# A change to a kernel

A Trainium2 kernel in Tile. Each change is traced through the code before it is run; then its result is given, and at the end why.

## The inputs

From the reference program:

~~~python
D_MODEL = 1024
BATCH = 1
SEQ = 512
DEPTH = 2
CHUNK = 64
Q_BLOCK = 128
PLE_DIM = 256
MIX_WIDTH = D_MODEL // 2
POOL_WINDOWS = (2, 4, 8, 16)
POOL_GROUPS = len(POOL_WINDOWS)
POOL_GROUP_DIM = MIX_WIDTH // POOL_GROUPS
CONV_WIDTH = 3
ATTN_HEADS = 4
ATTN_HEAD_DIM = MIX_WIDTH // (2 * ATTN_HEADS)
ATTN_V_DIM = 2 * ATTN_HEAD_DIM
ATTN_QK_WIDTH = ATTN_HEADS * 2 * ATTN_HEAD_DIM
ATTN_V_WIDTH = ATTN_HEADS * ATTN_V_DIM
N_BRANCHES = 3
D_IN = 4 * MIX_WIDTH + 2 * ATTN_QK_WIDTH + ATTN_V_WIDTH + N_BRANCHES * D_MODEL
D_FF = 4 * D_MODEL
EPS = 1e-6
NEG_INF = -1e30
DEPTH_2 = 1
ROPE_THETA = 500000.0
NEG = -1e30
MLA_HEADS = 8
MLA_NOPE = 64
MLA_ROPE = 32
MLA_QK = MLA_NOPE + MLA_ROPE
MLA_V = 64
MLA_Q_LORA = 768
MLA_KV_LORA = 256
NSA_HEADS = 8
NSA_KV_GROUPS = 2
NSA_REP = NSA_HEADS // NSA_KV_GROUPS
NSA_HEAD = 64
NSA_ROT = NSA_HEAD // 4
CMP_LEN = 32
CMP_STRIDE = 16
CMP_HIDDEN = 256
SEL_LEN = 64
SEL_TOP = 8
SEL_Q_BLOCK = 64
WINDOW = 256
N_NSA_BRANCH = 3
N_BRANCH = 2
def setup_inputs(seed=0):
    out = dict(first_inputs(seed))
    for name, value in second_inputs(seed + 1).items():
        if name != "x":
            out[name + "_2"] = value
    return out
def setup_inputs(seed=0):
    import zlib
    import numpy as np
    out = dict(_drawn_inputs(seed))
    spreads = {}
    factors = {'lam_q1': 6.374,
     'lam_q2': 4.282,
     'norm_ple_g': 3.674,
     'ada_b_2': 7.103,
     'norm1_gain_2': 8.0,
     'mla_q_a_gain_2': 8.0,
     'mla_w_q_b_2': 7.754,
     'mla_kv_a_gain_2': 22.473,
     'mla_q_gain_2': 8.0,
     'mla_k_gain_2': 8.0,
     'nsa_q_gain_2': 8.0,
     'nsa_kc_gain_2': 8.0,
     'nsa_ks_gain_2': 35.486,
     'nsa_kw_gain_2': 30.709,
     'cmp_pos_k_2': 8.0,
     'cmp_w1_k_2': 8.0,
     'cmp_w2_k_2': 8.0,
     'cmp_pos_v_2': 8.0,
     'cmp_w1_v_2': 4.433,
     'cmp_w2_v_2': 3.607,
     'norm2_gain_2': 8.0}
    for name, (base, spread) in spreads.items():
        noise = np.random.default_rng([zlib.crc32(name.encode()), seed]).standard_normal(out[name].shape)
        drawn = base * np.exp(spread * noise) if base else spread * noise
        out[name] = __import__('jax').numpy.asarray(drawn.astype(out[name].dtype))
    for name, factor in factors.items():
        out[name] = (out[name] * factor).astype(out[name].dtype)
    return out
~~~

## The kernel

This version passes the check below. Parts that the changes do not touch are left out, as marked.

~~~python
import math
from contextlib import ExitStack
import concourse.bass as bass
import concourse.tile as tile
from concourse import mybir
from concourse._compat import with_exitstack
F32 = mybir.dt.float32
F32R = mybir.dt.float32r
I32 = mybir.dt.int32
AF = mybir.ActivationFunctionType
ALU = mybir.AluOpType
AX = mybir.AxisListType
PSUM = bass.MemoryType.PSUM
EPS = 1e-6
NEG = -1e30
T = 512
NT = 4
KD = 8
UC = 1024
C1 = [("g_mix", 8), ("g_mlp", 8), ("g_ple", 8), ("pool_s", 4), ("conv", 12), ("qg", 1), ("kg", 1), ("sub", 1)]
C2 = [("n1", 8), ("n2", 8), ("qa", 6), ("kva", 2), ("mq", 1), ("mk", 1), ("nq", 1), ("ks", 1), ("kw", 1), ("ada_b", 48)]
ROWS = [("mq_r", 32), ("mk_r", 32), ("ga", 96), ("gb", 96), ("kc_r", 64), ("pos_k", 32), ("pos_v", 32)]
CONST = [("ident", 128), ("causal", 128), ("window", 128), ("chunk", 128), ("cmpm", 128), ("rowok", 1), ("cnt", 16), ("sel", 256), ("inv", 24)]
def _offsets(spec, base=0):
    out = {}
    for n, w in spec:
        out[n] = (base, w)
        base += w
    return out, base
@with_exitstack
def model_kernel(ctx: ExitStack, tc: tile.TileContext, d: dict, out: bass.AP):
    nc = tc.nc
    pe, act, dve, pool, sp = nc.tensor, nc.scalar, nc.vector, nc.gpsimd, nc.sync
    cp = ctx.enter_context(tc.tile_pool(name="cp", bufs=1))
    qp = ctx.enter_context(tc.tile_pool(name="qp", bufs=2))
    wp = ctx.enter_context(tc.tile_pool(name="wp", bufs=2))
    tp = ctx.enter_context(tc.tile_pool(name="tp", bufs=2))
    sm = ctx.enter_context(tc.tile_pool(name="sm", bufs=4))
    dram = ctx.enter_context(tc.tile_pool(name="dram", bufs=1, space=bass.MemoryType.DRAM))
    ps = ctx.enter_context(tc.tile_pool(name="ps", bufs=2, space=PSUM))
    QB = {"u": 4, "qk": 4, "v": 2, "yc": 2, "yab": 2, "m": 2}
    def quad(tag, dt=F32R, name=None):
        return qp.tile([128, 4, T], dt, tag=tag, bufs=QB[tag], name=name or f"q_{tag}")
    def tmp(w=528, name="tmp"):
        return tp.tile([128, 528], F32, tag="tmp", bufs=5, name=name)
    def small(w, name="s"):
        return sm.tile([128, w], F32, tag=f"s{w}", bufs=6, name=f"{name}{w}")
    def acc(name="acc"):
        return ps.tile([128, T], F32, tag="acc", bufs=3, name=name)
    def psT(name="T"):
        return ps.tile([128, T], F32, tag="T", bufs=2, name=name)
    def psS(name="S"):
        return ps.tile([128, T], F32, tag="S", bufs=2, name=name)
    def psP(name="P"):
        return ps.tile([128, T], F32, tag="P", bufs=1, name=name)
    def f(ap):
        return ap.bitcast(F32)
    co, ncst = _offsets(CONST)
    cst = cp.tile([128, ncst], F32, name="cst")
    sp.dma_start(cst, d["cst"])
    def C(n):
        return cst[:, co[n][0] : co[n][0] + co[n][1]]
    c1o, n1 = _offsets(C1)
    c2o, n2 = _offsets(C2)
    cols = cp.tile([128, 2 * n1 + n2], F32, name="cols")
    sp.dma_start(cols, d["cols"])
    def col(layer, n, j=0, w=1):
        if layer < 2:
            b = layer * n1 + c1o[n][0] + j
        else:
            b = 2 * n1 + c2o[n][0] + j
        return cols[:, b : b + w]
    ro, nrow = _offsets(ROWS)
    rows = cp.tile([128, nrow], F32, name="rows")
    sp.dma_start(rows, d["rows"])
    def row(n):
        return rows[:, ro[n][0] : ro[n][0] + ro[n][1]]
    ident = C("ident")
    mk = cp.tile([128, 4, 128], F32R, name="mk")
    act.activation(mk, cst[:, 0:512].rearrange("p (a b) -> p a b", a=4), AF.Copy)
    identR, causalR, windowR, chunkR = (mk[:, i, :] for i in range(4))
    h = []
    def load_h(src):
        q = [quad("m", F32, name=f"h{j}") for j in range(2)]
        h[:] = [q[k // 4][:, k % 4, :] for k in range(KD)]
        for k in range(KD):
            sp.dma_start(h[k], src[k])
    load_h(d["xT"])
    home = [d["xT"]] + [dram.tile([KD, 128, T], F32, name=f"hd{j}") for j in range(2)]
    class W:
        def __init__(self, src, ncols):
            self.p = []
            for a in range(0, ncols, UC):
                w = min(UC, ncols - a)
                raw = wp.tile([128, UC], F32, tag="raw", bufs=3, name="raw")
                sp.dma_start(raw[:, :w], src[:, a : a + w])
                hi = wp.tile([128, UC], F32R, tag="whi", bufs=2, name="whi")
                lo = wp.tile([128, UC], F32R, tag="wlo", bufs=2, name="wlo")
                act.activation(hi[:, :w], raw[:, :w], AF.Copy)
                dve.tensor_sub(lo[:, :w], raw[:, :w], f(hi)[:, :w])
                self.p.append((hi, lo))
        def hi(self, a, w):
            return self.p[a // UC][0][:, a % UC : a % UC + w]
        def lo(self, a, w):
            return self.p[a // UC][1][:, a % UC : a % UC + w]
    def fm(out_ps, w, base, kts, hs, ls, start=True, stop=True):
        n = len(kts)
        for j, k in enumerate(kts):
            a = w.hi(base + j * 128, 128)
            pe.matmul(out_ps, a, hs(k), start=start and j == 0, stop=False)
            pe.matmul(out_ps, a, ls(k), start=False, stop=False)
        for j, k in enumerate(kts):
            pe.matmul(out_ps, w.lo(base + j * 128, 128), hs(k), start=False, stop=stop and j == n - 1)
    def tm(units, per, width, nk, hs, ls):
        o = [acc(), acc(), acc(), psP()]
        k = 0
        for src in units:
            w = W(src, per * width)
            for a in range(per):
                for t in range(NT):
                    s = slice(t * 128, t * 128 + 128)
                    pe.matmul(o[t][:, :width], hs(k)[:, s], w.hi(a * width, width), start=k == 0, stop=False)
                    pe.matmul(o[t][:, :width], hs(k)[:, s], w.lo(a * width, width), start=False, stop=False)
                    pe.matmul(o[t][:, :width], ls(k)[:, s], w.hi(a * width, width), start=False, stop=k == nk - 1)
                k += 1
        return o
    def split(hi, lo, src, scale=None):
        if scale is None:
            act.activation(hi, src, AF.Copy)
            dve.tensor_sub(lo, src, f(hi))
        else:
            act.activation(hi, src, AF.Copy, scale=scale)
            dve.scalar_tensor_tensor(out=lo, in0=src, scalar=scale, in1=f(hi), op0=ALU.mult, op1=ALU.subtract)
    def rsqrt(ss, w, inv_n, p=128):
        a = small(w, "ra")[:p]
        dve.tensor_scalar(a, ss, inv_n, EPS, op0=ALU.mult, op1=ALU.add)
        y = small(w, "ry")[:p]
        u = small(w, "ru")[:p]
        dve.tensor_scalar(u.bitcast(I32), a.bitcast(I32), 1, None, op0=ALU.logical_shift_right)
        dve.tensor_scalar(y.bitcast(I32), u.bitcast(I32), -1.0, float(0x5F3759DF), op0=ALU.mult, op1=ALU.add)
        for _ in range(3):
            dve.scalar_tensor_tensor(out=u, in0=y, scalar=-0.5, in1=y, op0=ALU.mult, op1=ALU.mult)
            dve.tensor_mul(u, u, a)
            dve.scalar_tensor_tensor(out=y, in0=u, scalar=1.5, in1=y, op0=ALU.add, op1=ALU.mult)
        return y
    def sumsq_step(box, src, first):
        if first:
            box.append(tp.tile([128, T], F32, tag="ss", bufs=1, name="ss"))
            act.activation(box[0], src, AF.Square)
        else:
            q = tmp()[:, :T]
            act.activation(q, src, AF.Square)
            dve.tensor_add(box[0], box[0], q)
    def tok_cols(box, inv_n, p_rows=128):
        t = psT()
        for j in range(NT):
            pe.transpose(t[:, j * 128 : j * 128 + 128], box[0][:, j * 128 : j * 128 + 128], ident)
        ss = small(4)
        dve.tensor_reduce(ss, t.rearrange("p (a b) -> p a b", a=NT), axis=AX.X, op=ALU.add)
        return rsqrt(ss, 4, inv_n)
    def tok_bcast(rc):
        t = psT()
        for j in range(NT):
            pe.transpose(t[:, j * 128 : j * 128 + 128], rc[:, j : j + 1].to_broadcast([128, 128]), ident)
        R = tp.tile([128, T], F32, tag="R", bufs=1, name="R")
        act.activation(R, t, AF.Copy)
        return R
    class Norm:
        def __init__(self, layer, gname):
            self.layer, self.g = layer, gname
            self.q = [quad("u", name=f"u{j}") for j in range(4)]
            self.box = []
        def hs(self, k):
            return self.q[k // 4][:, k % 4, :]
        def ls(self, k):
            return self.q[2 + k // 4][:, k % 4, :]
        def step(self, k):
            split(self.hs(k), self.ls(k), h[k], col(self.layer, self.g, k))
            sumsq_step(self.box, h[k], k == 0)
        def finish(self):
            self.rc = tok_cols(self.box, 1.0 / 1024)
            self.R = tok_bcast(self.rc)
    ang = cp.tile([128, 5, 24], F32, name="ang")
    posi = cp.tile([128, 5], I32, name="posi")
    sp.dma_start(posi, d["pos"])
    posf = cp.tile([128, 5], F32, name="posf")
    dve.tensor_copy(posf, posi)
    for j in range(5):
        dve.tensor_scalar(ang[:, j, :], C("inv"), posf[:, j : j + 1], None, op0=ALU.mult)
    turn = cp.tile([128, 5, 24], F32, name="turn")
    BIG = 12582912.0
# ... lines 192 to 197 left out
    for cw in (CW1, CW2, CW3):
        dve.scalar_tensor_tensor(out=ang, in0=turn, scalar=-cw, in1=ang, op0=ALU.mult, op1=ALU.add)
    dve.tensor_scalar(ang, ang, 3.1415925, -3.1415925, op0=ALU.min, op1=ALU.max)
    cosT = cp.tile([128, 5, 24], F32, name="cosT")
    sinT = cp.tile([128, 5, 24], F32, name="sinT")
    act.activation(sinT, ang, AF.Sin)
    act.activation(ang, ang, AF.Abs)
    dve.tensor_scalar(ang, ang, -1.0, math.pi / 2, op0=ALU.mult, op1=ALU.add)
    act.activation(cosT, ang, AF.Sin)
    mod = cp.tile([128, 48], F32, name="mod")
    ctile = cp.tile([128, 1024], F32, name="ctile")
    sp.dma_start(ctile, d["c"])
    ct2 = wp.tile([128, UC], F32, tag="raw", bufs=3, name="ct2")
    act.activation(ct2[:, :1024], ctile, AF.Tanh, scale=0.5)
    dve.scalar_tensor_tensor(out=ctile, in0=ct2[:, :1024], scalar=1.0, in1=ctile, op0=ALU.add, op1=ALU.mult)
    dve.tensor_scalar(ctile, ctile, 0.5, None, op0=ALU.mult)
    ada_left = list(range(48))
    def ada_step(n=1):
        for _ in range(min(n, len(ada_left))):
            j = ada_left.pop(0)
            w = wp.tile([128, UC], F32, tag="raw", bufs=3, name="adaw")
            sp.dma_start(w[:, :1024], d["ada"][j])
            dve.scalar_tensor_tensor(
                out=w[:, :1024], in0=w[:, :1024], scalar=1.0, in1=ctile, op0=ALU.mult, op1=ALU.mult,
                accum_out=mod[:, j : j + 1],
            )
    def softmax_part(S, nk, E, sums, off=0):
        m = small(1, "mx")
        dve.tensor_reduce(m, S[:, off:nk], axis=AX.X, op=ALU.max, negate=True)
        act.activation(E[:, off:nk], S[:, off:nk], AF.Exp, bias=m, accum_out=sums)
    def newE():
        return tp.tile([128, T], F32, tag="E", bufs=3, name="E")
    def transposed(E, lo_k, nk):
        t = psT()
        for b in range(lo_k, nk):
            s = slice(b * 128, b * 128 + 128)
            pe.transpose(t[:, s], E[:, s], ident)
        ah = tp.tile([128, T], F32R, tag="ath", bufs=2, name="ath")
        al = tp.tile([128, T], F32R, tag="atl", bufs=2, name="atl")
        s = slice(lo_k * 128, nk * 128)
        split(ah[:, s], al[:, s], t[:, s])
        return ah, al
    norm = Norm(0, "g_mix")
    for k in range(KD):
        norm.step(k)
    for L in range(2):
        lam_init = 0.8 - 0.6 * math.exp(-0.3 * L)
        norm.finish()
        u, R, rc = norm, norm.R, norm.rc
        lamt = tmp()[:, :256]
        sp.dma_start(lamt, d["lam"][L])
        lv = lamt.rearrange("p (a b c) -> p a b c", a=2, b=2)
        lp = tmp()[:, :128].rearrange("p (a c) -> p a c", a=2)
# ... lines 251 to 254 left out
        lam = cp.tile([128, 1], F32, name=f"lam{L}")
        dve.tensor_sub(lam, le[:, 0:1], le[:, 1:2])
        dve.tensor_scalar(lam, lam, lam_init, None, op0=ALU.add)
        qg8 = cp.tile([128, 1], F32, name=f"qg8{L}")
        dve.tensor_scalar(qg8, col(L, "qg"), 0.125, None, op0=ALU.mult)
        subg = cp.tile([128, 1], F32, name=f"subg{L}")
        dve.tensor_scalar(subg, col(L, "sub"), 1.0 - lam_init, None, op0=ALU.mult)
        qk = {}
        for ci, nm in enumerate("qk"):
            o = tm([d["qkv"][L, ci, j] for j in range(4)], 2, 512, 8, u.hs, u.ls)
            th, tl = quad("qk", name=nm + "h"), quad("qk", name=nm + "l")
            g = qg8 if nm == "q" else col(L, "kg")
            for t in range(NT):
                z = tmp()[:, :T]
                q = tmp()[:, :T]
                act.activation(q, o[t], AF.Square, scale=rc[:, t : t + 1])
                act.activation(z, o[t], AF.Copy, scale=rc[:, t : t + 1])
                ss = small(8)
                dve.tensor_reduce(ss, q.rearrange("p (a b) -> p a b", a=8), axis=AX.X, op=ALU.add)
                rs = rsqrt(ss, 8, 1.0 / 64)
                zv = z.rearrange("p (a b) -> p a b", a=8)
                dve.tensor_tensor(out=zv, in0=zv, in1=rs.unsqueeze(2).to_broadcast([128, 8, 64]), op=ALU.mult)
                tt = psT()
                for hh in range(4):
# ... lines 279 to 285 left out
        for t in range(NT):
            split(vh[:, t, :], vl[:, t, :], o[t], rc[:, t : t + 1])
        ych, ycl = quad("yc", name="ych"), quad("yc", name="ycl")
        for i in range(NT):
            nk = (i + 1) * 128
            qs = slice(i * 128, i * 128 + 128)
            o = psP()
            for hh in range(4):
                sums = small(2, "sums")
                Es = []
                for b in range(2):
                    r = slice(64 * b, 64 * b + 64)
                    S = psS()
                    pe.matmul(S[:, :nk], qh[r, hh, qs], kh[r, hh, :nk], start=True, stop=False)
                    pe.matmul(S[:, :nk], qh[r, hh, qs], kl[r, hh, :nk], start=False, stop=False)
                    pe.matmul(S[:, :nk], ql[r, hh, qs], kh[r, hh, :nk], start=False, stop=False)
                    pe.matmul(S[:, qs], identR, chunkR, start=False, stop=True)
                    E = newE()
                    softmax_part(S, nk, E, sums[:, b : b + 1])
# ... lines 305 to 312 left out
                ah, al = transposed(Es[0], 0, i + 1)
                ov = o[:, hh * 128 : hh * 128 + 128]
                for b in range(i + 1):
                    ks = slice(b * 128, b * 128 + 128)
                    vs = slice(hh * 128, hh * 128 + 128)
                    pe.matmul(ov, ah[:, ks], vh[:, b, vs], start=b == 0, stop=False)
                    pe.matmul(ov, ah[:, ks], vl[:, b, vs], start=False, stop=False)
                    pe.matmul(ov, al[:, ks], vh[:, b, vs], start=False, stop=b == i)
            q = tmp()[:, :T]
            act.activation(q, o, AF.Square)
# ... lines 323 to 326 left out
            dve.tensor_tensor(
                out=y.rearrange("p (a b) -> p a b", a=4), in0=o.rearrange("p (a b) -> p a b", a=4),
                in1=rs.unsqueeze(2).to_broadcast([128, 4, 128]), op=ALU.mult,
            )
            tt = psT()
            for hh in range(4):
                pe.transpose(tt[:, hh * 128 : hh * 128 + 128], y[:, hh * 128 : hh * 128 + 128], ident)
            split(ych[:, :, qs], ycl[:, :, qs], tt.rearrange("p (a b) -> p a b", a=4), subg)
        def proj(n):
            w = W(d["wfm"][L, n], 1024)
            o = acc()
            fm(o, w, 0, range(8), u.hs, u.ls)
            return o
        yah, yal = quad("yab", name="yah"), quad("yab", name="yal")
        pw = W(d["pw"][L], 512)
        for g, win in enumerate((2, 4, 8, 16)):
            o = proj(g)
            a = tmp()
            pool.memset(a[:, :16], 0.0)
            dve.tensor_mul(a[:, 16:], o, R)
            cur, width = a, 1
            while width < win:
                nxt = tmp()
                dve.tensor_add(nxt[:, 2 * width - 1 :], cur[:, 2 * width - 1 :], cur[:, width - 1 : 528 - width])
                cur, width = nxt, 2 * width
            fix = small(16, "fix")
            dve.tensor_mul(fix[:, :win], cur[:, 16 : 16 + win], C("cnt")[:, :win])
            dve.tensor_sub(fix[:, :win], fix[:, :win], a[:, 16 : 16 + win])
            dve.scalar_tensor_tensor(out=cur[:, 16:], in0=cur[:, 16:], scalar=1.0 / win, in1=a[:, 16:], op0=ALU.mult, op1=ALU.subtract)
            dve.tensor_copy(cur[:, 16 : 16 + win], fix[:, :win])
            ph = tp.tile([128, T], F32R, tag="ath", bufs=2, name="ph")
            pl = tp.tile([128, T], F32R, tag="atl", bufs=2, name="pl")
            split(ph, pl, cur[:, 16:])
            o2 = acc()
            pe.matmul(o2, pw.hi(g * 128, 128), ph, start=True, stop=False)
            pe.matmul(o2, pw.hi(g * 128, 128), pl, start=False, stop=False)
            pe.matmul(o2, pw.lo(g * 128, 128), ph, start=False, stop=True)
            split(yah[:, g, :], yal[:, g, :], o2, col(L, "pool_s", g))
        m = [quad("m", F32, name=f"m{j}") for j in range(2)]
        def branch(bi, yh, yl, last):
            for n2_ in range(4):
                gates = []
                for a in range(2):
                    n = 2 * n2_ + a
                    o = proj(16 + bi * 8 + n)
                    z = tp.tile([128, T], F32, tag="gate", bufs=2, name="gate")
                    dve.tensor_mul(z, o, R)
                    act.activation(z, z, AF.Tanh, scale=0.5)
                    gates.append(z)
                w = W(d["wbr"][L, bi, n2_], 1024)
                for a in range(2):
                    n = 2 * n2_ + a
                    o = acc()
                    fm(o, w, a * 512, range(4), lambda k: yh[:, k, :], lambda k: yl[:, k, :])
                    mv = m[n // 4][:, n % 4, :]
                    if bi == 0:
                        dve.scalar_tensor_tensor(out=mv, in0=gates[a], scalar=1.0, in1=o, op0=ALU.add, op1=ALU.mult)
                    else:
                        dve.scalar_tensor_tensor(out=gates[a], in0=gates[a], scalar=1.0, in1=o, op0=ALU.add, op1=ALU.mult)
                        dve.tensor_add(mv, mv, gates[a])
                    if last:
                        split(mq[n // 4][:, n % 4, :], mq[2 + n // 4][:, n % 4, :], mv, 0.5)
        branch(0, yah, yal, False)
        ybh, ybl = quad("yab", name="ybh"), quad("yab", name="ybl")
        for g in range(4):
# ... lines 392 to 396 left out
            z = tmp()
            pool.memset(z[:, :2], 0.0)
            dve.tensor_mul(z[:, 2 : 2 + T], z1[:, :T], R)
            y = tmp()[:, :T]
            act.activation(y, z[:, 2 : 2 + T], AF.Copy, scale=col(L, "conv", 2 * 4 + g))
            dve.scalar_tensor_tensor(out=y, in0=z[:, 1 : 1 + T], scalar=col(L, "conv", 4 + g), in1=y, op0=ALU.mult, op1=ALU.add)
            dve.scalar_tensor_tensor(out=y, in0=z[:, 0:T], scalar=col(L, "conv", g), in1=y, op0=ALU.mult, op1=ALU.add)
            ob = proj(8 + g)
            dve.tensor_mul(y, y, R)
            dve.tensor_mul(y, y, ob)
            split(ybh[:, g, :], ybl[:, g, :], y)
        branch(1, ybh, ybl, False)
        mq = [quad("qk", name=f"mq{j}") for j in range(4)]
        branch(2, ych, ycl, True)
        load_h(home[L])
        norm = Norm(L, "g_mlp")
        for n in range(KD):
            w = W(d["wo"][L, n], 1024)
            o = acc()
            fm(o, w, 0, range(8), lambda k: mq[k // 4][:, k % 4, :], lambda k: mq[2 + k // 4][:, k % 4, :])
            dve.tensor_add(h[n], h[n], o)
            norm.step(n)
        norm.finish()
        u, R = norm, norm.R
# ... lines 421 to 423 left out
        for half in range(2):
            hd = [quad("qk", name="hd") for _ in range(4)] + [quad("v", name="hd") for _ in range(2)] + [quad("yc", name="hd") for _ in range(2)]
            for n in range(16):
                w = W(d["up"][L, half * 16 + n], 1024)
                o = acc()
                fm(o, w, 0, range(8), u.hs, u.ls)
                a = tmp()[:, :T]
                act.activation(a, o, AF.Relu)
                dve.tensor_mul(a, a, o)
                split(hd[n // 4][:, n % 4, :], hd[4 + n // 4][:, n % 4, :], a)
                ada_step()
            if half:
                nxt = Norm(L, "g_ple")
            for n in range(KD):
                o = acc()
                for c in range(2):
                    w = W(d["down"][L, half, n, c], 1024)
                    fm(
                        o, w, 0, range(c * 8, c * 8 + 8),
                        lambda k: hd[k // 4][:, k % 4, :], lambda k: hd[4 + k // 4][:, k % 4, :],
                        start=c == 0, stop=c == 1,
                    )
# ... lines 446 to 448 left out
                if half:
                    nxt.step(n)
        norm = nxt
        norm.finish()
        u, R = norm, norm.R
        pq = quad("yab", name="pq")
        for k in range(2):
            t = tmp()[:, :T]
            sp.dma_start(t, d["pT"][L, k])
            split(pq[:, k, :], pq[:, 2 + k, :], t)
        if L == 0:
            nxt = Norm(1, "g_mix")
        else:
            nxt, box = None, []
        for n4 in range(2):
            pj = W(d["ple"][L, n4], 1024)
            for a in range(4):
                n = 4 * n4 + a
                w = W(d["pg"][L, n], 1024)
                o = acc()
                fm(o, w, 0, range(8), u.hs, u.ls)
                z = tp.tile([128, T], F32, tag="gate", bufs=2, name="gate")
                dve.tensor_mul(z, o, R)
                act.activation(z, z, AF.Tanh, scale=0.5)
                o2 = acc()
                fm(o2, pj, a * 256, range(2), lambda k: pq[:, k, :], lambda k: pq[:, 2 + k, :])
                dve.scalar_tensor_tensor(out=z, in0=z, scalar=1.0, in1=o2, op0=ALU.add, op1=ALU.mult)
                dve.scalar_tensor_tensor(out=h[n], in0=z, scalar=0.5, in1=h[n], op0=ALU.mult, op1=ALU.add)
                sp.dma_start(home[L + 1][n], h[n])
                if nxt:
                    nxt.step(n)
                else:
                    sumsq_step(box, h[n], n == 0)
        norm = nxt
    ada_step(48)
    dve.tensor_add(mod, mod, col(2, "ada_b", 0, 48))
    a1 = cp.tile([128, 8], F32, name="a1")
    dve.scalar_tensor_tensor(out=a1, in0=mod[:, 8:16], scalar=1.0, in1=col(2, "n1", 0, 8), op0=ALU.add, op1=ALU.mult)
    a2 = cp.tile([128, 8], F32, name="a2")
    dve.scalar_tensor_tensor(out=a2, in0=mod[:, 32:40], scalar=1.0, in1=col(2, "n2", 0, 8), op0=ALU.add, op1=ALU.mult)
    mqg = cp.tile([128, 1], F32, name="mqg")
    dve.tensor_scalar(mqg, col(2, "mq"), 96 ** -0.5, None, op0=ALU.mult)
    nqg = cp.tile([128, 1], F32, name="nqg")
    dve.tensor_scalar(nqg, col(2, "nq"), 0.125, None, op0=ALU.mult)
    class Modulated:
        def __init__(self, box, a, sh):
            R = tok_bcast(tok_cols(box, 1.0 / 1024))
            self.q = [quad("u", name=f"u{j}") for j in range(4)]
            for k in range(KD):
                t = tmp()[:, :T]
                dve.tensor_mul(t, h[k], R)
                dve.tensor_scalar(t, t, a[:, k : k + 1], mod[:, sh + k : sh + k + 1], op0=ALU.mult, op1=ALU.add)
                split(self.hs(k), self.ls(k), t)
        def hs(self, k):
            return self.q[k // 4][:, k % 4, :]
        def ls(self, k):
            return self.q[2 + k // 4][:, k % 4, :]
    u = Modulated(box, a1, 0)
    def proj2(n):
        w = W(d["w2fm"][n], 1024)
        o = acc()
        fm(o, w, 0, range(8), u.hs, u.ls)
        return o
    cq = [quad("qk", name=f"c{j}") for j in range(4)]
    def ch(k):
        return cq[k // 4][:, k % 4, :]
    def cl(k):
        return cq[2 + k // 4][:, k % 4, :]
    rcs = []
    for n0, nn, nm in ((0, 6, "qa"), (6, 2, "kva")):
        box = []
        for n in range(nn):
            o = proj2(n0 + n)
            split(ch(n0 + n), cl(n0 + n), o, col(2, nm, n))
            sumsq_step(box, o, n == 0)
        y = tok_cols(box, 1.0 / (128 * nn))
        keep = cp.tile([128, 4], F32, name=f"rc_{nm}")
# ... lines 526 to 528 left out
    G = cp.tile([128, 4, 24], F32, name="G")
    kpe = cp.tile([128, 4, 32], F32, name="kpe")
    pess = cp.tile([128, 4], F32, name="pess")
    vnsa = quad("v", name="vnsa")
    vn = vnsa.rearrange("p t (a b c) -> p t a b c", a=4, b=2)
    o = tm([d["w2c"][j] for j in range(4)], 2, 312, 8, u.hs, u.ls)
    def rope(dst, src, c, s, shape):
        hw = shape[-1]
        w = tmp()[:, : 2 * shape[0] * hw].rearrange("p (x a b) -> p x a b", x=2, a=shape[0])
# ... lines 538 to 560 left out
    for half in range(2):
# ... lines 562 to 608 left out
        for i in range(NT):
# ... lines 610 to 613 left out
            for hh in range(4):
                S = psS()
# ... lines 616 to 619 left out
                E = newE()
# ... lines 621 to 632 left out
            dve.tensor_reduce(yv, o.rearrange("p (a c b) -> p a b c", a=4, c=2), axis=AX.X, op=ALU.add)
            dve.tensor_tensor(out=yv, in0=yv, in1=rr.unsqueeze(2).to_broadcast([128, 4, 64]), op=ALU.mult)
            tt = psT()
            for c in range(2):
                pe.transpose(tt[:, c * 128 : c * 128 + 128], y[:, c * 128 : c * 128 + 128], ident)
            split(
                ymh[:, 2 * half : 2 * half + 2, qs], yml[:, 2 * half : 2 * half + 2, qs],
                tt[:, :256].rearrange("p (a b) -> p a b", a=2),
# ... lines 641 to 643 left out
    for ci in range(2):
        o = tm([d["w2ab"][ci, j] for j in range(4)], 2, 384, 8, u.hs, u.ls)
        for t in range(NT):
            z = tmp()[:, :384]
            q = tmp()[:, :384]
            act.activation(q, o[t][:, :384], AF.Square)
            act.activation(z, o[t][:, :384], AF.Copy)
            ss = small(6)
            dve.tensor_reduce(ss, q.rearrange("p (a b) -> p a b", a=6), axis=AX.X, op=ALU.add)
            rs = rsqrt(ss, 6, 1.0 / 64)
            zv = z.rearrange("p (a b) -> p a b", a=6)
            dve.tensor_tensor(out=zv, in0=zv, in1=rs.unsqueeze(2).to_broadcast([128, 6, 64]), op=ALU.mult)
            zr = zv[:, :, 0:16]
            dve.tensor_tensor(out=zr, in0=zr, in1=row("gb" if ci else "ga").rearrange("p (a b) -> p a b", a=6), op=ALU.mult)
            rope(zr, zr, cosT[:, t, 16:24], sinT[:, t, 16:24], (6, 8))
            tt = psT()
            for hh in range(3):
                pe.transpose(tt[:, hh * 128 : hh * 128 + 128], z[:, hh * 128 : hh * 128 + 128], ident)
            s = slice(t * 128, t * 128 + 128)
            tv = tt[:, :384].rearrange("p (a b) -> p a b", a=3)
            if ci == 0:
                split(nqh[:, 0:3, s], nql[:, 0:3, s], tv, nqg)
            else:
                split(nqh[:, 3, s], nql[:, 3, s], tv[:, 0], nqg)
                split(nkq[:, 0, s], nkq[:, 2, s], tv[:, 1], col(2, "ks"))
                split(nkq[:, 1, s], nkq[:, 3, s], tv[:, 2], col(2, "kw"))
    kcb = cp.tile([128, 2, 64], F32R, name="kcb")
    pool.memset(f(kcb), 0.0)
    vcb = quad("v", name="vcb")[:, 0:2, :]
    vcv = vcb.rearrange("p g (r c e) -> p g r c e", r=4, c=2)
    pool.memset(f(vcb), 0.0)
    def fold(o, w, name):
        t = tmp()[:64, :w]
        act.activation(t, o[64:128, :w], AF.Copy)
        z = tmp()[:64, :w]
        dve.tensor_add(z, t, o[0:64, :w])
        return z
    for which in range(2):
        o = proj2(8 + which)
        xs = quad("m", name="xs")
        x = xs.rearrange("p a b -> p (a b)").rearrange("p (j c s) -> p j c s", j=16, c=2)
        X = wp.tile([128, UC], F32, tag="raw", bufs=3, name="X").rearrange("p (j g n) -> p j g n", j=16, g=2)
        pool.memset(X[:, :, :, 31:32], 0.0)
        pr = row("pos_k" if which == 0 else "pos_v").rearrange("p (a j) -> p a j", a=2)
        ov = o.rearrange("p (n j a) -> p a j n", j=8, a=2)
        for g in range(2):
            for par in range(2):
                gs = slice(64 * g, 64 * g + 64)
                for jj in range(2):
                    dve.tensor_tensor(
                        out=X[64 * par : 64 * par + 64, 8 * jj : 8 * jj + 8, g, 0:31], in0=ov[gs, par, :, jj : jj + 31],
                        in1=pr[gs, par, 8 * jj : 8 * jj + 8].unsqueeze(2).to_broadcast([64, 8, 31]), op=ALU.add,
                    )
        Xf = X.rearrange("p j g n -> p j (g n)")
        act.activation(x[:, :, 0, :], Xf, AF.Copy)
        dve.tensor_sub(x[:, :, 1, :], Xf, f(x[:, :, 0, :]))
        xl = xs.rearrange("p a b -> p (a b)").rearrange("p (j c) -> p j c", j=16)
        o = psP()
        for j4 in range(4):
            w = W(d["w1"][which, j4], 1024)
            for j in range(4):
                jj = 4 * j4 + j
                pe.matmul(o[:, :256], xl[:, jj, :], w.hi(j * 256, 256), start=jj == 0, stop=False)
                pe.matmul(o[:, :256], xl[:, jj, :], w.lo(j * 256, 256), start=False, stop=jj == 15)
        z = fold(o, 256, "hid")
        th = tmp()[:64, :256]
        act.activation(th, z, AF.Tanh, scale=0.5)
        dve.scalar_tensor_tensor(out=z, in0=th, scalar=1.0, in1=z, op0=ALU.add, op1=ALU.mult)
        tt = psT()
        for c in range(2):
            pe.transpose(tt[:, c * 64 : c * 64 + 64], z[:, c * 128 : c * 128 + 128], ident[:64, :64])
        hsx = tp.tile([128, T], F32R, tag="ath", bufs=2, name="hs")[:, :256].rearrange("p (a b c) -> p a b c", a=2, b=2)
        split(hsx[:, :, 0, :], hsx[:, :, 1, :], tt[:, :128].rearrange("p (a b) -> p a b", a=2), 0.5)
        w = W(d["wc2"][which], 128)
        o = psP()
        for c in range(2):
            lt = hsx[:, c, :, :].rearrange("p a b -> p (a b)")
            pe.matmul(o[:, :64], lt, w.hi(c * 64, 64), start=c == 0, stop=False)
            pe.matmul(o[:, :64], lt, w.lo(c * 64, 64), start=False, stop=c == 1)
        z = fold(o, 64, "kc")
        if which == 0:
            q = tmp()[:64, :64]
            ss = small(1, "kcs")
            act.activation(q, z, AF.Square, accum_out=ss[:64])
            rs = rsqrt(ss[:64], 1, 1.0 / 64, p=64)
            kd = tmp()[:64, :128]
            dve.tensor_scalar(kd[:, :64], z, rs, None, op0=ALU.mult)
            dve.tensor_mul(kd[:, :64], kd[:, :64], row("kc_r")[:64])
            kr = kd[:, 0:16].unsqueeze(1)
            rope(kr, kr, cosT[:64, 4, 16:24], sinT[:64, 4, 16:24], (1, 8))
            dve.tensor_copy(kd[:, 64:128], kd[:, :64])
            tt = psT()
            pe.transpose(tt[:, :64], kd, ident[:64, :64])
            for g in range(2):
                rs_, cs_ = slice(64 * g, 64 * g + 64), slice(32 * g, 32 * g + 32)
                split(kcb[rs_, 0, cs_], kcb[rs_, 1, cs_], tt[rs_, cs_])
        else:
            for g in range(2):
                tt = psT()
                pe.matmul(tt[:, :64], C("sel")[:64, g * 128 : g * 128 + 128], z, start=True, stop=True)
                for r in range(4):
                    rs_ = slice(32 * r, 32 * r + 32)
                    split(vcv[rs_, g, r, 0, :], vcv[rs_, g, r, 1, :], tt[rs_, :64])
    ynh, ynl = quad("yab", name="ynh"), quad("yab", name="ynl")
    for i in range(NT):
        nk = (i + 1) * 128
        w0 = max(0, i - 2) * 128
        qs = slice(i * 128, i * 128 + 128)
        S = psS()
        for r in range(4):
# ... lines 754 to 780 left out
        for g in range(2):
# ... lines 782 to 785 left out
            for r in range(4):
                for br in range(2):
                    k0 = 0 if br == 0 else w0
                    S = psS()
# ... lines 790 to 795 left out
                    E = newE()
# ... lines 797 to 821 left out
    for bi, (yh, yl) in enumerate(((ymh, yml), (ynh, ynl))):
        if bi == 1:
            mq = [quad("qk", name=f"mq{j}") for j in range(4)]
        for n2_ in range(4):
            gates = []
            for a in range(2):
                o = proj2(10 + bi * 8 + 2 * n2_ + a)
                z = tp.tile([128, T], F32, tag="gate", bufs=2, name="gate")
# ... lines 830 to 852 left out
    for part, (k0, kn_) in enumerate(((0, 16), (16, 6))):
        hd = [quad("qk", name="hd") for _ in range(4)] + [quad("v", name="hd") for _ in range(2)] + [quad("yc", name="hd") for _ in range(2)]
        for n in range(kn_):
# ... lines 856 to 858 left out
            z = tp.tile([128, T], F32, tag="gate", bufs=2, name="gate")
# ... lines 860 to 878 left out
def layout(inputs):
# ... lines 880 to 882 left out
    def fmu(w):
        K, N = w.shape
        return w.reshape(K // 128, 128, N // 128, 128).transpose(2, 1, 0, 3).reshape(N // 128, 128, K)
    def tmu(w, per):
        K, N = w.shape
        return w.reshape(K // 128 // per, per, 128, N).transpose(0, 2, 1, 3).reshape(K // 128 // per, 128, per * N)
    def colsof(v):
        return v.reshape(-1, 128).T
# ... lines 891 to 897 left out
    def pairs(w):
        x = fmu(w)
        return x.reshape(4, 2, 128, 512).transpose(0, 2, 1, 3).reshape(4, 128, 1024)
# ... lines 901 to 909 left out
    for l in range(2):
        c += [colsof(g["norm_mix_g"][l]), colsof(g["norm_mlp_g"][l]), colsof(g["norm_ple_g"][l]), colsof(g["pool_scale"][l])]
        c += [colsof(g["conv_w"][l].reshape(-1))]
        c += [np.tile(g["q_norm_g"][l], 2)[:, None], np.tile(g["k_norm_g"][l], 2)[:, None], g["sub_norm_g"][l][:, None]]
# ... lines 914 to 917 left out
    for n in ("nsa_q_gain_2", "nsa_ks_gain_2", "nsa_kw_gain_2"):
        c += [np.tile(np.concatenate([one(16), g[n][0][16:]]), 2)[:, None]]
# ... lines 920 to 922 left out
    r = [g["mla_q_gain_2"][0][64:], g["mla_k_gain_2"][0][64:], np.tile(q, 6), np.concatenate([np.tile(q, 2), np.tile(ks, 2), np.tile(kw, 2)])]
    r += [g["nsa_kc_gain_2"][0]]
    r = [np.broadcast_to(x[None], (128, x.size)) for x in r]
    for n in ("cmp_pos_k_2", "cmp_pos_v_2"):
        r += [np.tile(g[n][0].reshape(16, 2, 64).transpose(2, 1, 0).reshape(64, 32), (2, 1))]
# ... lines 928 to 953 left out
    pt[:64, 4] = np.tile(pos[ends], 2)
# ... lines 955 to 974 left out
def kernel(**inputs):
    import concourse.bacc as bacc
    import numpy as np
    from concourse.bass_utils import run_bass_kernel_spmd
    arrays = layout(inputs)
    nc = bacc.Bacc("TRN2", target_bir_lowering=False, num_devices=1)
    d = {n: nc.dram_tensor(n, a.shape, mybir.dt.from_np(a.dtype), kind="ExternalInput").ap() for n, a in arrays.items()}
    out = nc.dram_tensor("out", (8, 128, T), F32, kind="ExternalOutput").ap()
    with tile.TileContext(nc) as tc:
        model_kernel(tc, d, out)
    r = run_bass_kernel_spmd(nc, [arrays], core_ids=[0])
    return np.ascontiguousarray(r.results[0]["out"].reshape(1024, T).T)[None]
~~~

## The check

Each version is built for the chip and then run in the instruction-level simulator with its race detector on. The run must end, and the outputs must be finite and agree with the reference within bounds. A version can fail by a data race, a semaphore race, a deadlock, NaN or inf, wrong values, a read of memory that it has not written, or a refusal by the build. The simulator fills memory that was never written with NaN and refuses most reads of bytes that still belong to an earlier tile. Tile gives a tile its slot at its first write; tiles of one tag take their slots in the order in which the code first writes them, while other ready work may be reordered; a deadlock over slots is found when the kernel is built. The race detector takes semaphore waits and drains, with what follows from them, as order. Queue order serves between TensorE's matmuls and transposes, except in the row-tile case below; on another engine it does not order a compute instruction's write after an earlier compute instruction's read, whatever the distance. It also counts as data races, when nothing orders them, two engines on one PSUM bank and 32-partition quadrant, reads included; two matmuls from different row tiles of one tiling mode into one bank and quadrant; and two Pool instructions in which different Q7 cores both read or both write the same 16 partitions, the cores being counted from each operand's start partition. A wait on an engine's compute instruction covers its earlier compute instructions. Most reads of SBUF or PSUM bytes last written under another tensor's name are refused, padding included.

## Change 1, to the kernel above

~~~diff
--- before.py
+++ after.py
@@ -16,7 +16,7 @@
 T = 512
 NT = 4
 KD = 8
-UC = 1024
+UC = 512
 C1 = [("g_mix", 8), ("g_mlp", 8), ("g_ple", 8), ("pool_s", 4), ("conv", 12), ("qg", 1), ("kg", 1), ("sub", 1)]
 C2 = [("n1", 8), ("n2", 8), ("qa", 6), ("kva", 2), ("mq", 1), ("mk", 1), ("nq", 1), ("ks", 1), ("kw", 1), ("ada_b", 48)]
 ROWS = [("mq_r", 32), ("mk_r", 32), ("ga", 96), ("gb", 96), ("kc_r", 64), ("pos_k", 32), ("pos_v", 32)]
@@ -88,34 +88,37 @@
     load_h(d["xT"])
     home = [d["xT"]] + [dram.tile([KD, 128, T], F32, name=f"hd{j}") for j in range(2)]
     class W:
-        def __init__(self, src, ncols):
+        def __init__(self, src, ncols, width=128):
             self.p = []
-            for a in range(0, ncols, UC):
-                w = min(UC, ncols - a)
-                raw = wp.tile([128, UC], F32, tag="raw", bufs=3, name="raw")
+            self.step = UC // width * width
+            for a in range(0, ncols, self.step):
+                w = min(self.step, ncols - a)
+                raw = wp.tile([128, UC], F32, tag="raw", bufs=4, name="raw")
                 sp.dma_start(raw[:, :w], src[:, a : a + w])
-                hi = wp.tile([128, UC], F32R, tag="whi", bufs=2, name="whi")
-                lo = wp.tile([128, UC], F32R, tag="wlo", bufs=2, name="wlo")
+                hi = wp.tile([128, UC], F32R, tag="whi", bufs=3, name="whi")
+                lo = wp.tile([128, UC], F32R, tag="wlo", bufs=3, name="wlo")
                 act.activation(hi[:, :w], raw[:, :w], AF.Copy)
                 dve.tensor_sub(lo[:, :w], raw[:, :w], f(hi)[:, :w])
                 self.p.append((hi, lo))
         def hi(self, a, w):
-            return self.p[a // UC][0][:, a % UC : a % UC + w]
+            return self.p[a // self.step][0][:, a % self.step : a % self.step + w]
         def lo(self, a, w):
-            return self.p[a // UC][1][:, a % UC : a % UC + w]
+            return self.p[a // self.step][1][:, a % self.step : a % self.step + w]
     def fm(out_ps, w, base, kts, hs, ls, start=True, stop=True):
         n = len(kts)
-        for j, k in enumerate(kts):
-            a = w.hi(base + j * 128, 128)
-            pe.matmul(out_ps, a, hs(k), start=start and j == 0, stop=False)
-            pe.matmul(out_ps, a, ls(k), start=False, stop=False)
-        for j, k in enumerate(kts):
-            pe.matmul(out_ps, w.lo(base + j * 128, 128), hs(k), start=False, stop=stop and j == n - 1)
+        for c in range(0, n, 4):
+            part = list(enumerate(kts))[c : c + 4]
+            for j, k in part:
+                a = w.hi(base + j * 128, 128)
+                pe.matmul(out_ps, a, hs(k), start=start and j == 0, stop=False)
+                pe.matmul(out_ps, a, ls(k), start=False, stop=False)
+            for j, k in part:
+                pe.matmul(out_ps, w.lo(base + j * 128, 128), hs(k), start=False, stop=stop and j == n - 1)
     def tm(units, per, width, nk, hs, ls):
         o = [acc(), acc(), acc(), psP()]
         k = 0
         for src in units:
-            w = W(src, per * width)
+            w = W(src, per * width, width)
             for a in range(per):
                 for t in range(NT):
                     s = slice(t * 128, t * 128 + 128)
@@ -204,22 +207,24 @@
     act.activation(ang, ang, AF.Abs)
     dve.tensor_scalar(ang, ang, -1.0, math.pi / 2, op0=ALU.mult, op1=ALU.add)
     act.activation(cosT, ang, AF.Sin)
-    mod = cp.tile([128, 48], F32, name="mod")
+    mod2 = cp.tile([128, 2, 48], F32, name="mod")
     ctile = cp.tile([128, 1024], F32, name="ctile")
     sp.dma_start(ctile, d["c"])
-    ct2 = wp.tile([128, UC], F32, tag="raw", bufs=3, name="ct2")
-    act.activation(ct2[:, :1024], ctile, AF.Tanh, scale=0.5)
-    dve.scalar_tensor_tensor(out=ctile, in0=ct2[:, :1024], scalar=1.0, in1=ctile, op0=ALU.add, op1=ALU.mult)
+    for j in range(2):
+        cv = ctile[:, j * 512 : j * 512 + 512]
+        ct2 = tmp()[:, :512]
+        act.activation(ct2, cv, AF.Tanh, scale=0.5)
+        dve.scalar_tensor_tensor(out=cv, in0=ct2, scalar=1.0, in1=cv, op0=ALU.add, op1=ALU.mult)
     dve.tensor_scalar(ctile, ctile, 0.5, None, op0=ALU.mult)
-    ada_left = list(range(48))
+    ada_left = [(a, j) for j in range(48) for a in range(2)]
     def ada_step(n=1):
         for _ in range(min(n, len(ada_left))):
-            j = ada_left.pop(0)
-            w = wp.tile([128, UC], F32, tag="raw", bufs=3, name="adaw")
-            sp.dma_start(w[:, :1024], d["ada"][j])
+            a, j = ada_left.pop(0)
+            w = wp.tile([128, UC], F32, tag="raw", bufs=4, name="adaw")
+            sp.dma_start(w, d["ada"][j][:, a * UC : a * UC + UC])
             dve.scalar_tensor_tensor(
-                out=w[:, :1024], in0=w[:, :1024], scalar=1.0, in1=ctile, op0=ALU.mult, op1=ALU.mult,
-                accum_out=mod[:, j : j + 1],
+                out=w, in0=w, scalar=1.0, in1=ctile[:, a * UC : a * UC + UC], op0=ALU.mult, op1=ALU.mult,
+                accum_out=mod2[:, a, j : j + 1],
             )
     def softmax_part(S, nk, E, sums, off=0):
         m = small(1, "mx")
@@ -338,7 +343,11 @@
             fm(o, w, 0, range(8), u.hs, u.ls)
             return o
         yah, yal = quad("yab", name="yah"), quad("yab", name="yal")
-        pw = W(d["pw"][L], 512)
+        pwr = tmp()[:, :T]
+        sp.dma_start(pwr, d["pw"][L])
+        pwh = tp.tile([128, T], F32R, tag="pwh", bufs=1, name="pwh")
+        pwl = tp.tile([128, T], F32R, tag="pwl", bufs=1, name="pwl")
+        split(pwh, pwl, pwr)
         for g, win in enumerate((2, 4, 8, 16)):
             o = proj(g)
             a = tmp()
@@ -354,13 +363,13 @@
             dve.tensor_sub(fix[:, :win], fix[:, :win], a[:, 16 : 16 + win])
             dve.scalar_tensor_tensor(out=cur[:, 16:], in0=cur[:, 16:], scalar=1.0 / win, in1=a[:, 16:], op0=ALU.mult, op1=ALU.subtract)
             dve.tensor_copy(cur[:, 16 : 16 + win], fix[:, :win])
-            ph = tp.tile([128, T], F32R, tag="ath", bufs=2, name="ph")
-            pl = tp.tile([128, T], F32R, tag="atl", bufs=2, name="pl")
+            ph = tp.tile([128, T], F32R, tag="ph", bufs=1, name="ph")
+            pl = tp.tile([128, T], F32R, tag="pl", bufs=1, name="pl")
             split(ph, pl, cur[:, 16:])
             o2 = acc()
-            pe.matmul(o2, pw.hi(g * 128, 128), ph, start=True, stop=False)
-            pe.matmul(o2, pw.hi(g * 128, 128), pl, start=False, stop=False)
-            pe.matmul(o2, pw.lo(g * 128, 128), ph, start=False, stop=True)
+            pe.matmul(o2, pwh[:, g * 128 : g * 128 + 128], ph, start=True, stop=False)
+            pe.matmul(o2, pwh[:, g * 128 : g * 128 + 128], pl, start=False, stop=False)
+            pe.matmul(o2, pwl[:, g * 128 : g * 128 + 128], ph, start=False, stop=True)
             split(yah[:, g, :], yal[:, g, :], o2, col(L, "pool_s", g))
         m = [quad("m", F32, name=f"m{j}") for j in range(2)]
         def branch(bi, yh, yl, last):
@@ -431,7 +440,7 @@
                 act.activation(a, o, AF.Relu)
                 dve.tensor_mul(a, a, o)
                 split(hd[n // 4][:, n % 4, :], hd[4 + n // 4][:, n % 4, :], a)
-                ada_step()
+                ada_step(2)
             if half:
                 nxt = Norm(L, "g_ple")
             for n in range(KD):
@@ -461,7 +470,6 @@
         else:
             nxt, box = None, []
         for n4 in range(2):
-            pj = W(d["ple"][L, n4], 1024)
             for a in range(4):
                 n = 4 * n4 + a
                 w = W(d["pg"][L, n], 1024)
@@ -470,8 +478,9 @@
                 z = tp.tile([128, T], F32, tag="gate", bufs=2, name="gate")
                 dve.tensor_mul(z, o, R)
                 act.activation(z, z, AF.Tanh, scale=0.5)
+                pj = W(d["ple"][L, n4][:, a * 256 : a * 256 + 256], 256)
                 o2 = acc()
-                fm(o2, pj, a * 256, range(2), lambda k: pq[:, k, :], lambda k: pq[:, 2 + k, :])
+                fm(o2, pj, 0, range(2), lambda k: pq[:, k, :], lambda k: pq[:, 2 + k, :])
                 dve.scalar_tensor_tensor(out=z, in0=z, scalar=1.0, in1=o2, op0=ALU.add, op1=ALU.mult)
                 dve.scalar_tensor_tensor(out=h[n], in0=z, scalar=0.5, in1=h[n], op0=ALU.mult, op1=ALU.add)
                 sp.dma_start(home[L + 1][n], h[n])
@@ -480,7 +489,9 @@
                 else:
                     sumsq_step(box, h[n], n == 0)
         norm = nxt
-    ada_step(48)
+    ada_step(96)
+    mod = cp.tile([128, 48], F32, name="mod")
+    dve.tensor_add(mod, mod2[:, 0], mod2[:, 1])
     dve.tensor_add(mod, mod, col(2, "ada_b", 0, 48))
     a1 = cp.tile([128, 8], F32, name="a1")
     dve.scalar_tensor_tensor(out=a1, in0=mod[:, 8:16], scalar=1.0, in1=col(2, "n1", 0, 8), op0=ALU.add, op1=ALU.mult)
@@ -682,21 +693,22 @@
         o = proj2(8 + which)
         xs = quad("m", name="xs")
         x = xs.rearrange("p a b -> p (a b)").rearrange("p (j c s) -> p j c s", j=16, c=2)
-        X = wp.tile([128, UC], F32, tag="raw", bufs=3, name="X").rearrange("p (j g n) -> p j g n", j=16, g=2)
-        pool.memset(X[:, :, :, 31:32], 0.0)
         pr = row("pos_k" if which == 0 else "pos_v").rearrange("p (a j) -> p a j", a=2)
         ov = o.rearrange("p (n j a) -> p a j n", j=8, a=2)
-        for g in range(2):
-            for par in range(2):
-                gs = slice(64 * g, 64 * g + 64)
-                for jj in range(2):
+        for jj in range(2):
+            X = tmp()[:, :T].rearrange("p (j g n) -> p j g n", j=8, g=2)
+            pool.memset(X[:, :, :, 31:32], 0.0)
+            js = slice(8 * jj, 8 * jj + 8)
+            for g in range(2):
+                for par in range(2):
+                    gs = slice(64 * g, 64 * g + 64)
                     dve.tensor_tensor(
-                        out=X[64 * par : 64 * par + 64, 8 * jj : 8 * jj + 8, g, 0:31], in0=ov[gs, par, :, jj : jj + 31],
-                        in1=pr[gs, par, 8 * jj : 8 * jj + 8].unsqueeze(2).to_broadcast([64, 8, 31]), op=ALU.add,
+                        out=X[64 * par : 64 * par + 64, :, g, 0:31], in0=ov[gs, par, :, jj : jj + 31],
+                        in1=pr[gs, par, js].unsqueeze(2).to_broadcast([64, 8, 31]), op=ALU.add,
                     )
-        Xf = X.rearrange("p j g n -> p j (g n)")
-        act.activation(x[:, :, 0, :], Xf, AF.Copy)
-        dve.tensor_sub(x[:, :, 1, :], Xf, f(x[:, :, 0, :]))
+            Xf = X.rearrange("p j g n -> p j (g n)")
+            act.activation(x[:, js, 0, :], Xf, AF.Copy)
+            dve.tensor_sub(x[:, js, 1, :], Xf, f(x[:, js, 0, :]))
         xl = xs.rearrange("p a b -> p (a b)").rearrange("p (j c) -> p j c", j=16)
         o = psP()
         for j4 in range(4):
~~~

### Trace

1. The diff, hunk by hunk.
 - `UC` goes from 1024 to 512, so tiles of tags `raw`, `whi`, `wlo` are 2 KiB per partition.
 - `W` gets `width` and `self.step`; `raw` has 4 slots, `whi` and `wlo` 3 each. `hi` and `lo` index by `step`.
 - `fm` walks the k-tiles in groups of four. `tm` passes `width`.
 - `mod` becomes `mod2`, shape [128, 2, 48], from pool `cp`, with `name="mod"`. `ct2` moves to tag `tmp` in two halves. `ada_left` holds 96 pairs, and `adaw` holds half a row.
 - `pw` becomes `pwr` (tag `tmp`), `pwh` and `pwl`. `ph` and `pl` get their own tags in `tp`, one slot each.
 - `ada_step(2)` replaces `ada_step()` in the up loop.
 - `pj` becomes a 256-column `W` built per `a`.
 - After the layers, `ada_step(96)`, then a new `mod` from `cp` with `name="mod"`, then an add of the two halves.
 - `X` is built in two halves from tag `tmp`.

2. `W` indexing. For 1024 columns at the default width, `step` = 512 // 128 * 128 = 512, giving two pieces. In `tm` with width 312, `step` is 312: `hi(312, 312)` yields piece 1, offset 0. Width 384 likewise, and 512 gives two full pieces. For `w1`, `hi(j * 256, 256)` yields offsets 0, 256 of piece 0 and 0, 256 of piece 1. For `wc2`, 128 columns sit in one piece. No printed slice crosses a piece. Each piece's `[:, :w]` is written before it is read.

3. `fm` flags. For n = 8, group 0 has j = 0..3, with `start=start and j == 0` true once. The `lo` matmuls of group 0 have stop false, and group 1's last `lo` at j = 7 carries stop. With n = 2 there is one group and stop falls at j = 1. For `base = a * 512` and n = 4, all columns lie in piece a. The sum is only reordered, and accumulation still starts once per bank.

4. Do three `whi` slots suffice? In `proj`, pieces p0, p1 of one `W` take slots 0 and 1. The next `W` puts its p0 in slot 2 and its p1 in slot 0 once the first `W`'s group 0 has run. Grouped `fm` finishes with p0 before touching p1, so that release depends only on earlier matmuls. In `branch`, the `wbr` pieces serve a = 0 and a = 1 with no other `W` between. A `W` that stayed live across another two-piece `W` would be tighter: `pw` and `pj` were such cases, and both are gone from that role. `pj` now comes after the `fm` on `pg` and uses one piece. The MLA lines that may hold several `W` objects are left out; nothing is concluded from them.

5. `raw` sharing. `adaw` takes a `raw` slot, is filled wholly by `sp.dma_start(w, ...)`, and is read and written in place by the same `scalar_tensor_tensor`. Its source slice `a * UC : a * UC + UC` is 0:512 or 512:1024, the whole 1024 row across both. The slot frees after that instruction, so nothing is circular.

6. Count of ada work. The up loop makes 2 layers x 2 halves x 16 = 64 calls, each taking up to 2, so all 96 pairs are done by call 48. `ada_step(96)` finds none left. Pairs run (0,0), (1,0), (0,1), ... (1,47), so every `mod2[:, a, j]` is written. The sum of the halves equals the former full dot product, up to rounding.

7. `ct2`: `tmp()[:, :512]` is written by Tanh, then read by the DVE op that updates `cv`. Two tiles of five slots, each released at once. Both halves of `ctile` are covered before the 0.5 scale.

8. `pwr`, `pwh`, `pwl`: DMA fills 512 columns, `split` writes both results, and the slot of `pwr` is released. `pwh` and `pwl` with one slot each are rewritten in layer 1 only after layer 0's matmuls. `ph` with one slot: trip g = 1 writes it after trip 0's three matmuls, which depend on nothing of trip 1. Those matmul operands are SBUF F32R, PSUM output `acc`; legal.

9. Space. `raw` falls 12 to 8 KiB, `whi` and `wlo` 8 to 6 each, a saving of 8 KiB; `pwh`, `pwl`, `ph`, `pl` add 8 KiB. The `mod2` tile adds 384 bytes at most. Growth is slight.

10. `X` halves: jj = 0 writes j 0..7 through `ov[gs, par, :, 0:31]`, jj = 1 through `1:32`. The memset fills column 31 and the four `tensor_tensor` fill 0..30 for both g and both partition halves, so all 512 columns exist before `act.activation` reads. `x[:, js, 0, :]` covers 0..7 then 8..15. Complete.

11. The two `cp` tiles. The lines are `mod2 = cp.tile([128, 2, 48], F32, name="mod")` and later `mod = cp.tile([128, 48], F32, name="mod")`, neither with a `tag`. Pool `cp` has `bufs=1`. Do they share a slot? Without a tag, the tile's name serves, taken from the variable when no name is given. That an explicit name takes the place of the variable is supported by `keep = cp.tile([128, 4], F32, name=f"rc_{nm}")`: it runs twice under one variable, with names `rc_qa` and `rc_kva`, apparently both kept in `rcs`, which one slot keyed on the variable could not serve. `lam{L}`, `qg8{L}`, `subg{L}` follow the same habit. So both tiles fall under tag `mod`, with one slot sized to the larger, 384 bytes.

12. Following the slot. `mod2` takes it at its first accumulator write in layer 0. Its last reader is `dve.tensor_add(mod, mod2[:, 0], mod2[:, 1])`. That instruction is also the first write of the new `mod`, which needs the slot. The slot frees only after every accessor of `mod2` has run, this add among them. The add waits for a release that waits for the add. No second slot exists, and no reordering helps, because the cycle is within one instruction. A slot cycle is found when the kernel is built.

13. Weighing. Weight pieces, matmul groups, ada columns and `X` close on the printed lines. The shared name in a one-slot pool is a cycle on every schedule and is met at build, before any value is computed. The remaining doubt is whether tiles of equal name but different variables really share a tag. The forecast is a deadlock over the `mod` slot.

Verdict before the run: it deadlocks (chance of passing: 8 in 100).

### Result

The version deadlocked.

~~~text
DeadlockException: Deadlock detected!
Tile mod_14918 (needed by I-14919, InstTensorTensor from kernel.py::494) is waiting for a slot of tag 'mod' (without tag= or offset=, a tile's tag is its name) of pool 'cp' (bufs=1); all of that tag's slots are held by mod_119.
Tile whi_15055 (needed by I-15057, InstActivation from kernel.py::100) is waiting for a slot of tag 'whi' (without tag= or offset=, a tile's tag is its name) of pool 'wp' (bufs=3); all of that tag's slots are held by whi_15008, whi_15014, whi_15049.
Tile raw_15137 (needed by I-15138, InstDMACopy from kernel.py::97) is waiting for a slot of tag 'raw' (without tag= or offset=, a tile's tag is its name) of pool 'wp' (bufs=4); all of that tag's slots are held by raw_15053, raw_15089, raw_15095, raw_15131.
Tile tmp_14987 (needed by I-14988, InstTensorTensor from kernel.py::510) is waiting for a slot of tag 'tmp' (without tag= or offset=, a tile's tag is its name) of pool 'tp' (bufs=5); all of that tag's slots are held by tmp_14962, tmp_14967, tmp_14972, tmp_14977, tmp_14982.
If the tiles on a line above must be live at the same time, raise bufs= for their tag or give some of them another tag.
  line 995, in kernel: with tile.TileContext(nc) as tc:
~~~

## Trying a fix

Steps 11 and 12 already found this: `mod_14918`, needed by I-14919, waits for the one slot of tag `mod` in pool `cp`, held by `mod_119`, which is `mod2`. The `whi`, `raw` and `tmp` stalls stand behind it. Summing in place needs no second tile.

~~~diff
--- before.py
+++ after.py
@@ -491,6 +491,6 @@
         norm = nxt
     ada_step(96)
-    mod = cp.tile([128, 48], F32, name="mod")
-    dve.tensor_add(mod, mod2[:, 0], mod2[:, 1])
+    mod = mod2[:, 0]
+    dve.tensor_add(mod, mod, mod2[:, 1])
     dve.tensor_add(mod, mod, col(2, "ada_b", 0, 48))
     a1 = cp.tile([128, 8], F32, name="a1")
~~~

The add now writes the first half of the tile it reads, element onto same element, so no slot is requested and the cycle is gone. Later slices of `mod` read a view of a tile that stays live, and no bytes are added to `cp`. The risk left is a fault that the early stall hid: the left-out MLA lines may keep more weight pieces live than the three `whi` slots. A pass is more likely. Chance of passing: 77 in 100.

The patched version passed the check.

The pass confirms that the one-slot cycle was the fault and that the patched kernel holds no second one that the check finds; the patched version was not run on a chip. The patch cures the fault: the halves are summed in place, so no instruction asks for a second slot of tag `mod`. It gives up the separate sum tile and overwrites the first half of `mod2`. A distinct `name=` on either tile is another place to mend, at the price of a second slot in `cp`.

## Why change 1 failed

The message states the deciding rule: a tile without `tag=` or `offset=` takes its name as its tag, and in pool `cp` with `bufs=1` that tag has one slot. An instruction that first writes one tile of the tag while reading the other can never start. Before the change there was one `mod`, and `dve.tensor_add(mod, mod, col(2, "ada_b", 0, 48))` updated it in place.

On a chip. The build stops while the instructions are being ordered, so no program exists and nothing reaches a chip.

The trace in hindsight. The forecast was right. Steps 11 and 12 decided it.

Step 4's account of the slots holds for `proj` and `branch`. It does not take up `tm`, which runs its pieces through its own loop, not `fm`, and also finishes with one piece before it reads the next.

Step 11's inference from `rc_{nm}` rested on lines partly left out; the message confirms it, and step 13's doubt about equal names under different variables is settled. The patched version keeps the `whi`, `raw` and `tmp` counts, so those waits were no second fault. Step 4 left the MLA weights open; the pass settles that their slots suffice.

To carry over. When a change adds a tile to a `bufs=1` pool without `tag=` or `offset=`, compare its name, which is the variable's where no `name=` is given, with the tag or name of every other tile of that pool. If two match, check whether any use of the first tile is the second tile's first write itself or has to wait for it; the read in that first write is the case here.
